# A change to a kernel

A Trainium2 kernel in raw Bass. Each change is traced through the code before it is run; then its result is given, and at the end why.

## The inputs

From the reference program:

~~~python
D_MODEL = 1024
BATCH = 1
SEQ = 1024
DEPTH = 2
DEC_BATCH = 8
DEC_SEQ = 1
PAST_LEN = 8192
PAGE_SIZE = 128
D_MIX = D_MODEL
S5_WIDTH = D_MIX // 4
S5_GROUP = 16
S5_GROUPS = S5_WIDTH // S5_GROUP
S5_STATE = 64
S5_DT_MIN = 1e-3
S5_DT_MAX = 1e-1
MLA_HEADS = 8
MLA_NOPE = 64
MLA_ROPE = 32
MLA_V = 64
MLA_WIDTH = MLA_HEADS * MLA_V
MLA_Q_LORA = D_MODEL // 4
MLA_KV_LORA = D_MODEL // 8
MLA_SCALE = (MLA_NOPE + MLA_ROPE) ** -0.5
ROPE_THETA = 10000.0
GLA_HEADS = 4
GLA_WIDTH = D_MIX - S5_WIDTH - MLA_WIDTH
GLA_DV = GLA_WIDTH // GLA_HEADS
GLA_DK = GLA_DV // 2
GLA_GATE_RANK = 16
GLA_GATE_NORM = 16.0
GLA_CHUNK = 64
D_FF = 11 * D_MODEL // 4
CONV_W = 3
QBLOCK = 128
RMS_EPS = 1e-6
NEG_INF = -1e30
IN_SPLITS = (S5_WIDTH, MLA_Q_LORA, MLA_KV_LORA, MLA_ROPE, GLA_HEADS * GLA_DK, GLA_HEADS * GLA_DK, GLA_WIDTH, GLA_GATE_RANK, GLA_WIDTH)
D_IN = sum(IN_SPLITS)
kernel_name = 'hymba_style_s5_mla_gla_convglu_step'
~~~

The reference program's inputs, by name, type and shape:

~~~text
x_prompt: float32 [1, 1024, 1024]
x_sample: float32 [8, 1, 1024]
cache_mla_ckv: float32 [2, 640, 128, 128]
cache_mla_krope: float32 [2, 640, 128, 32]
page_table: int32 [8, 64]
state_s5: float32 [2, 8, 16, 64, 2]
state_gla: float32 [2, 8, 4, 32, 64]
state_ffn_conv: float32 [2, 8, 2, 2816]
norm_mix_g: float32 [2, 1024]
w_in: float32 [2, 1024, 1456]
s5_a_re: float32 [2, 16, 64]
s5_a_im: float32 [2, 16, 64]
s5_log_dt: float32 [2, 16]
s5_b_re: float32 [2, 16, 64, 16]
s5_b_im: float32 [2, 16, 64, 16]
s5_c_re: float32 [2, 16, 16, 64]
s5_c_im: float32 [2, 16, 16, 64]
s5_d: float32 [2, 256]
s5_w_glu: float32 [2, 256, 256]
s5_b_glu: float32 [2, 256]
mla_q_norm_g: float32 [2, 256]
mla_w_qb: float32 [2, 256, 768]
mla_kv_norm_g: float32 [2, 128]
mla_w_uk: float32 [2, 128, 8, 64]
mla_w_uv: float32 [2, 128, 8, 64]
gla_w_gate: float32 [2, 16, 128]
gla_b_gate: float32 [2, 128]
gla_norm_g: float32 [2, 256]
w_out: float32 [2, 1024, 1024]
norm_ffn_g: float32 [2, 1024]
w_ffn_in: float32 [2, 1024, 5632]
ffn_conv_w: float32 [2, 3, 2816]
ffn_conv_b: float32 [2, 2816]
w_ffn_out: float32 [2, 2816, 1024]
norm_final_g: float32 [1024]
~~~

## The kernel

This version passes the check below. Parts that the changes do not touch are left out, as marked.

~~~python
import math
import concourse.bass as bass
from concourse import mybir
F32 = mybir.dt.float32
F32R = mybir.dt.float32r
I32 = mybir.dt.int32
U32 = mybir.dt.uint32
ALU = mybir.AluOpType
ACT = mybir.ActivationFunctionType
AX = mybir.AxisListType.X
P = 128
D_MODEL = 1024
SEQ = 1024
DEPTH = 2
SAMPLES = 8
PAST_LEN = 8192
PAGE = 128
TOKENS = SEQ + SAMPLES
# ... lines 19 to 24 left out
HEADS, NOPE, ROPE, V_DIM, LATENT, Q_LORA = 8, 64, 32, 64, 128, 256
MLA_SCALE = (NOPE + ROPE) ** -0.5
GLA_HEADS, GLA_DK, GLA_DV, GLA_RANK, GLA_CHUNK = 4, 32, 64, 16, 64
GLA_NORM = 16.0
D_FF = 2816
FT = D_FF // P
# ... lines 31 to 33 left out
KEYS_ROW = 8
QW = P + SAMPLES
KEYS_GROUP = 4
GATHERS = PAST_LEN // (P * KEYS_ROW)
GROUPS = PAST_LEN // (P * KEYS_GROUP)
# ... lines 39 to 49 left out
class Steps:
    def __init__(self, eng, sem, base=0):
        self.eng, self.sem, self.base, self.n = eng, sem, base, 0
    def link(self, ins):
        self.n += 1
        ins.then_inc(self.sem, 1)
        self.eng.wait_ge(self.sem, self.base + self.n)
# ... lines 57 to 59 left out
class Trunk:
    def __init__(self, nc, I, O, scratch):
        self.nc, self.I, self.O, self.scratch = nc, I, O, scratch
# ... lines 63 to 67 left out
        self.big = sb("big", [P, FT * TOKENS])
        self.wring = sb("wring", [P, 3 * D_FF])
        at = lambda name, shape, word, dt=F32R: nc.alloc_sbuf_tensor_at(name, shape, dt, offset=base + 4 * word)
# ... lines 71 to 83 left out
        self.kH = two("kH", [P, 512], (wring_at + 1344, wring_at + 2368))
        self.kL = two("kL", [P, 512], (wring_at + 1856, big_at + 21040))
        self.qpart = at("qpart", [P, SAMPLES * QW + 64], big_at + 21552)
        assert tail + 6 * D_MODEL <= KT * TOKENS + FT * TOKENS + 3 * D_FF
        self.cst = sb("cst", [P, CONST_COLS])
        self.rstd = sb("rstd", [P, TOKENS])
        self.s5par = sb("s5par", [P, 40, S5_GROUPS])
# ... lines 91 to 93 left out
        self.idx_f = sb("idx_f", [P, GATHERS, SAMPLES])
        self.idx_i = sb("idx_i", [P, GATHERS, SAMPLES], I32)
        self.idx_cur = sb("idx_cur", [P, 2, SAMPLES], I32)
        self.small = sb("small", [P, 64])
        self.ps = nc.alloc_psum_tensor("ps", [P, 8, 512], F32)
    def sb(self, name, shape, dt=F32):
        return self.nc.alloc_sbuf_tensor(name, shape, dt)
    def sem(self, name):
        s = self.nc.alloc_semaphore(name)
        self.sems.append(s)
        return s
# ... lines 105 to 108 left out
    def C(self, name, w=None):
        a, n = CONST_AT[name]
        return self.cst[:, a:a + (w or n)]
# ... lines 112 to 120 left out
        last = None
# ... lines 122 to 129 left out
        last = None
        for k, (wh, wl, xh, xl) in enumerate(terms):
# ... lines 132 to 143 left out
        nc, I, ps, xT, big, vec, cst, idx_f = self.nc, self.I, self.ps, self.xT, self.big, self.vec, self.cst, self.idx_f
        ident = self.C("ident", P)
# ... lines 146 to 199 left out
                dve.tensor_scalar(idx_f[:, :, :].rearrange("p g b -> p b g"), page, float(ROWS_PAGE), self.C("row"), ALU.mult, ALU.add).then_inc(z_dve, 1)
    def project(self):
        nc, ps, xT, hc, rstd, wring, s5par = self.nc, self.ps, self.xT, self.hc, self.rstd, self.wring, self.s5par
        L, T, V, C = self.of_layer, self.T, self.V, self.C
# ... lines 204 to 223 left out
        slot = lambda m: wring[:, (m % 4) * D_MODEL:(m % 4 + 1) * D_MODEL].rearrange("p (k c) -> p k c", k=KT)
        w_in = L("w_in").rearrange("(k p) n -> p k n", p=P)
        ones, ident = C("ones"), C("ident", P)
# ... lines 227 to 234 left out
        big = self.big
# ... lines 236 to 405 left out
    def s5(self):
        nc, ps, hc, big = self.nc, self.ps, self.hc, self.big
        L, T, V, C, W, par = self.of_layer, self.T, self.V, self.C, self.W, self.par
        ident, half_swap = C("ident", P), C("half_swap")
# ... lines 410 to 444 left out
        H = [W(2048 + i * 16 * HW, 16 * HW).rearrange("p (g k) -> p g k", g=16) for i in range(2)]
# ... lines 446 to 631 left out
    def gla(self):
        nc, ps, hc, big = self.nc, self.ps, self.hc, self.big
        L, T, V, C, W = self.of_layer, self.T, self.V, self.C, self.W
        ident, gmask, hblock = C("ident", P), C("gla_mask"), C("head_block")
# ... lines 636 to 663 left out
        at = [0]
        def take(n):
            at[0] += n
            return W(at[0] - n, n)
# ... lines 668 to 671 left out
        S = [take(256) for _ in range(RING)]
        um = take(256)
        osb = [take(256) for _ in range(2)]
        sq = take(256)
        st = take(8)
# ... lines 677 to 679 left out
        qs = take(64)
# ... lines 681 to 798 left out
                def spread(n):
                    if n >= 2:
                        act.wait_ge(c_o, n - 1)
                    t = n * P
                    for h in range(GLA_HEADS):
                        act.activation(qe4[n % 2][32 * h:32 * h + 32, h, :], qe[32 * h:32 * h + 32, t:t + P], ACT.Copy)
                    act.activation(qpad[n % 2][:, 0, 0:64], qe[:, t:t + 64], ACT.Copy)
                    act.activation(qpad[n % 2][:, 1, 64:128], qe[:, t + 64:t + 128], ACT.Copy).then_inc(c_pad, 1)
# ... lines 807 to 857 left out
                def back(n):
                    w = P if n < NB else SAMPLES
                    dve.wait_ge(c_o, n + 1)
                    if n >= 2:
                        dve.wait_ge(c_ot, n - 1)
                    o, o4 = osb[n % 2][0:w], osb[n % 2][0:w].rearrange("p (h v) -> p h v", h=4)
                    s.link(dve.tensor_copy(o, ps[0:w, 4 + n % 2, 0:256]))
                    s.link(TT(sq[0:w], o, o, ALU.mult))
                    s.link(dve.tensor_reduce(st[0:w, 0:4], sq[0:w].rearrange("p (h v) -> p h v", h=4), AX, ALU.add))
                    TS(st[0:w, 0:4], st[0:w, 0:4], 1.0 / GLA_DV, EPS, ALU.mult, ALU.add).then_inc(c_var, 1)
                    dve.wait_ge(c_sd, n + 1)
                    s.link(dve.reciprocal(st[0:w, 0:4], st[0:w, 0:4]))
                    TT(o4, o4, st[0:w, 0:4].unsqueeze(2).to_broadcast([w, 4, 64]), ALU.mult).then_inc(c_on, 1)
# ... lines 871 to 887 left out
    def mla_prompt(self):
        nc, ps, hc, rstd, big = self.nc, self.ps, self.hc, self.rstd, self.big
        L, T, V, C, W = self.of_layer, self.T, self.V, self.C, self.W
        ident, ones, swap, causal = C("ident", P), C("ones"), C("rope_swap"), C("causal")
# ... lines 892 to 919 left out
        at = [1344]
        def take(n):
            at[0] += n
            return W(at[0] - n, n)
        wqn, wqr, wuk = ([take(n) for _ in range(2)] for n in (256, 256, P))
        wqn, wqr = ([w.rearrange("p (k c) -> p k c", k=2) for w in ws] for ws in (wqn, wqr))
        wuv = take(HEADS * V_DIM)
# ... lines 927 to 929 left out
        st = W(256, 16)
        self.qs = qs = W(1024, 64).rearrange("p (b h) -> p b h", b=8)
        self.qr = qr = W(1088, 64).rearrange("p (b h) -> p b h", b=8)
        self.ckv_s, self.kpe_s, self.ct_s = W(1184, 8), self.wring[0:ROPE, 1192:1200], self.wring[0:8, 1200:1328]
# ... lines 934 to 937 left out
        keys = [[T(0), T(1)], [T(12), T(13)]]
        query = [[T(14), T(15)], [T(20), T(21)]]
        prob, pT = [T(16), T(17)], [T(18), T(19)]
# ... lines 941 to 972 left out
        with nc.Block() as block:
# ... lines 974 to 1008 left out
            def _(pe):
# ... lines 1010 to 1062 left out
                def scores(u):
                    p, z, q = units[u]
                    if u % NV == 0:
                        drained(pe, step_of[p, 6])
                        drained(pe, step_of[p, 9])
                        pe.wait_ge(d_kp, 4)
                    if u >= 2:
                        pe.wait_ge(e_p, u - 1)
                    n = (q + 1) * P
                    for c in range(0, n, 512):
                        w = min(512, n - c)
                        last = pe.matmul(ps[:, 2 * (u % 2) + c // 512, 0:w], query[p % 2][z][0:KQ, q * P:(q + 1) * P],
                                         keys[p % 2][z][0:KQ, c:c + w], start=True, stop=True)
                    last.then_inc(e_s, 1)
                def transposes(u):
                    p, z, q = units[u]
                    pe.wait_ge(e_p, u + 1)
                    for g in range(banks_of[u]):
                        at = first_bank[u] + g
                        if at >= 2:
                            pe.wait_ge(e_te, at - 1)
                        for kb in range(4 * g, min(4 * g + 4, q + 1)):
                            last = pe.transpose(ps[:, 4 + at % 2, (kb % 4) * P:(kb % 4 + 1) * P], prob[u % 2][:, kb * P:(kb + 1) * P], ident)
                        last.then_inc(e_t, 1)
                def values(u):
                    p, z, q = units[u]
                    pe.wait_ge(e_te, first_bank[u + 1])
                    if u >= 1:
                        pe.wait_ge(e_oe, u)
                    h = 2 * p + z
                    for kb in range(q + 1):
                        last = pe.matmul(ps[:, 6, 0:V_DIM], pT[u % 2][:, kb * P:(kb + 1) * P], vt[:, kb, h * V_DIM:(h + 1) * V_DIM],
                                         start=(kb == 0), stop=(kb == q))
                    last.then_inc(e_o, 1)
# ... lines 1097 to 1126 left out
            def _(act):
# ... lines 1128 to 1159 left out
                def exponentials(u):
                    p, z, q = units[u]
                    act.wait_ge(e_nb, u + 1)
                    if u >= 2:
                        act.wait_ge(e_t, first_bank[u - 1])
                    n = (q + 1) * P
                    act.activation(prob[u % 2][:, 0:n], ps[:, 2 * (u % 2):2 * (u % 2) + 2, :].rearrange("p b n -> p (b n)")[:, 0:n],
                                   ACT.Exp, bias=st[:, u % 2:u % 2 + 1], scale=MLA_SCALE,
                                   accum_out=st[:, 2 + u % 2:3 + u % 2]).then_inc(e_p, 1)
                def output(u):
                    p, z, q = units[u]
                    act.wait_ge(e_r, u + 1)
                    act.wait_ge(e_o, u + 1)
                    act.activation(otok[p % 2][:, q, z * V_DIM:(z + 1) * V_DIM], ps[:, 6, 0:V_DIM], ACT.Copy,
                                   scale=st[:, 4 + u % 2:5 + u % 2]).then_inc(e_oe, 1)
# ... lines 1175 to 1196 left out
            def _(dve):
                TT, TS, STT = dve.tensor_tensor, dve.tensor_scalar, dve.scalar_tensor_tensor
# ... lines 1199 to 1213 left out
                for m in range(2):
                    STT(T(9 + m), T(9 + m), V(V_QN + m), rstd[:, :], ALU.mult, ALU.mult).then_inc(d_n, 1)
                def drain(p, j):
# ... lines 1217 to 1222 left out
                    elif j < 10:
# ... lines 1224 to 1226 left out
                        if j < 6:
                            dve.sem_inc(e_xd, 1)
                        else:
                            for z in range(2):
                                rows = slice(ROPE * z, ROPE * z + ROPE)
                                last = TT(query[w][z][NOPE:KQ, :], cosq[rows], sinq[rows], ALU.add)
                            last.then_inc(e_xd, 1)
                            dve.wait_ge(e_xd, kinds[:k + 1].count("D"))
                            for z in range(2):
                                h = 2 * p + z
                                for i in range(4):
                                    dve.tensor_copy(qr[32 * i:32 * i + 32, :, h:h + 1], query[w][z][NOPE:KQ, SEQ:TOKENS].unsqueeze(2))
                    else:
                        for z in range(2):
                            h = 2 * p + z
                            last = dve.tensor_copy(qs[:, :, h:h + 1], ps[:, bank, z * SAMPLES:(z + 1) * SAMPLES].unsqueeze(2))
                        last.then_inc(e_xd, 1)
                def maxima(u):
                    p, z, q = units[u]
                    n = (q + 1) * P
                    dve.wait_ge(e_s, u + 1)
                    two = ps[:, 2 * (u % 2):2 * (u % 2) + 2, :].rearrange("p b n -> p (b n)")
                    s.link(TT(two[:, n - P:n], two[:, n - P:n], causal, ALU.add))
                    s.link(dve.reduce_max(st[:, 6 + u % 2:7 + u % 2], two[:, 0:n], AX))
                    if u >= 2:
                        dve.wait_ge(e_p, u - 1)
                    TS(st[:, u % 2:u % 2 + 1], st[:, 6 + u % 2:7 + u % 2], -MLA_SCALE, None, ALU.mult).then_inc(e_nb, 1)
                def reciprocals(u):
# ... lines 1255 to 1257 left out
                    dve.reciprocal(st[:, 4 + u % 2:5 + u % 2], st[:, 2 + u % 2:3 + u % 2]).then_inc(e_r, 1)
                def copies(u):
                    p, z, q = units[u]
                    for g in range(banks_of[u]):
                        at = first_bank[u] + g
                        w = (min(4 * g + 4, q + 1) - 4 * g) * P
                        dve.wait_ge(e_t, at + 1)
                        if u >= 2:
                            dve.wait_ge(e_o, u - 1)
                        dve.tensor_copy(pT[u % 2][:, 4 * g * P:4 * g * P + w], ps[:, 4 + at % 2, 0:w]).then_inc(e_te, 1)
                for j in (0, 4, 5, 6, 10):
                    drain(0, j)
                maxima(0)
                maxima(1)
                for t in range(1, QT, 2):
                    dve.wait_ge(e_vm, t + 1)
                    dve.tensor_copy(vt[:, t, :], ps[:, 5, :]).then_inc(e_vd, 1)
                dve.wait_ge(d_out, 64)
                for u in range(NU):
                    p, v = u // NV, u % NV
                    copies(u)
                    reciprocals(u)
                    if u + 2 < NU:
                        maxima(u + 2)
                    if 2 <= v < 2 + NS and p + 1 < PAIRS and STEPS[v - 2] == "D":
                        drain(p + 1, v - 2)
# ... lines 1284 to 1290 stand in the diff
        f_sd = self.sem("f_sd")
        f_q = self.sem("f_q")
# ... lines 1293 to 1354 stand in the diff
                sp.dma_start(wuv, L("mla_w_uv").rearrange("l h n -> l (h n)")).then_inc(f_wuv, 16)
            @block.gpsimd
# ... lines 1357 to 1580 stand in the diff
                    dve.tensor_copy(hc[rows, 2:6, SEQ:TOKENS], v[rows, :, z, :])
    def project_out(self):
        nc, xT, hc, sH, sL = self.nc, self.xT, self.hc, self.streamH, self.streamL
        o_w = self.sem("o_w")
        o_wh = self.sem("o_wh")
        o_wl = self.sem("o_wl")
        o_h = self.sem("o_h")
        o_l = self.sem("o_l")
        o_mm = self.sem("o_mm")
        o_ev = self.sem("o_ev")
        w_out = self.of_layer("w_out").rearrange("(k p) n -> p k n", p=P)
        raw = self.stream_raw[:, :, :].rearrange("p k n -> p (k n)")
        raw = [raw[:, m * D_MODEL:(m + 1) * D_MODEL] for m in range(KT)]
        wH, wL = self.downH, self.downL
        with nc.Block() as block:
            @block.sync
            def _(sp):
                for m in range(KT):
                    sp.dma_start(raw[m].rearrange("p (k c) -> p k c", k=KT), w_out[:, :, m * P:(m + 1) * P]).then_inc(o_w, 16)
# ... lines 1600 to 1612 left out
            def _(act):
                def weights(m):
# ... lines 1615 to 1617 left out
                    act.activation(wH[m % 2][:, :], raw[m], ACT.Copy).then_inc(o_wh, 1)
# ... lines 1619 to 1625 left out
            def _(dve):
                def weights(m):
                    dve.wait_ge(o_wh, m + 1)
                    dve.tensor_tensor(wL[m % 2][:, :], raw[m], wH[m % 2][:, :], ALU.subtract).then_inc(o_wl, 1)
                for k in range(KT):
                    dve.wait_ge(o_h, k + 1)
                    dve.tensor_tensor(sL[:, k, :], hc[:, k, :], sH[:, k, :], ALU.subtract).then_inc(o_l, 1)
                    if k < 2:
                        weights(k)
                for m in range(KT):
# ... lines 1636 to 1638 left out
                    dve.tensor_tensor(n3(xT[:, m, :]), n3(xT[:, m, :]), self.psn(3 * (m % 2)), ALU.add).then_inc(o_ev, 1)
    def ffn(self):
        nc, ps, xT, hc, rstd = self.nc, self.ps, self.xT, self.hc, self.rstd
        L, V, C, vec = self.of_layer, self.V, self.C, self.vec
        ident, ones = C("ident", P), C("ones")
# ... lines 1644 to 1673 left out
        raw = [work[:, i * D_MODEL:(i + 1) * D_MODEL].rearrange("p (k c) -> p k c", k=KT) for i in range(2)]
# ... lines 1675 to 1686 left out
        LINKS = 4
# ... lines 1688 to 1704 left out
        with nc.Block() as block:
# ... lines 1706 to 1827 left out
            def _(dve):
                TT, TS, STT = dve.tensor_tensor, dve.tensor_scalar, dve.scalar_tensor_tensor
# ... lines 1830 to 1850 left out
                def up(i, parity):
                    for t in range(2):
                        f = 2 * i + t
                        last = last_pair(i) and t == 1
                        st = Steps(dve, g_dve, f * LINKS + 1)
# ... lines 1856 to 1891 left out
    def final(self):
        nc, ps, xT, hc, big, rstd = self.nc, self.ps, self.xT, self.hc, self.big, self.rstd
        C, V = self.C, self.V
        ident, ones = C("ident", P), C("ones")
# ... lines 1896 to 1985 left out
    half = ROPE // 2
# ... lines 1987 to 1992 left out
def kernel(**inputs):
# ... lines 1994 to 1999 left out
    I = {n: nc.dram_tensor(f"in_{n}", a.shape, mybir.dt.from_np(a.dtype), kind="ExternalInput").ap() for n, a in arrays.items()}
# ... lines 2001 to 2008 left out
~~~

## The check

Each version is built for the chip and then run in the instruction-level simulator with its race detector on. The run must end, and the outputs must be finite and agree with the reference within bounds. A version can fail by a data race, a semaphore race, a deadlock, NaN or inf, wrong values, a read of memory that it has not written, or a refusal by the build. The simulator fills memory that was never written with NaN and refuses most reads of bytes that still belong to an earlier tile.

## Change 1, to the kernel above

~~~diff
--- before.py
+++ after.py
@@ -1284,7 +1284,7 @@
     def mla_sample(self):
         nc, ps, hc, big = self.nc, self.ps, self.hc, self.big
         L, T, V, C, W = self.of_layer, self.T, self.V, self.C, self.W
-        ident = C("ident", P)
+        ident, ones = C("ident", P), C("ones")
         f_zero = self.sem("f_zero")
         f_wuv = self.sem("f_wuv")
         f_self = self.sem("f_self")
@@ -1293,62 +1293,72 @@
         f_k = [[self.sem(f"f_k{s}_{b}") for b in range(SAMPLES)] for s in range(2)]
         f_idx = self.sem("f_idx")
         f_kt = self.sem("f_kt")
-        f_kh = self.sem("f_kh")
-        f_kte = self.sem("f_kte")
-        f_ls = self.sem("f_ls")
-        f_sa = self.sem("f_sa")
-        f_rl = self.sem("f_rl")
+        f_ke = [self.sem(f"f_ke{i}") for i in range(2)]
         f_rt = self.sem("f_rt")
         f_rte = self.sem("f_rte")
+        f_rs = self.sem("f_rs")
         f_s = self.sem("f_s")
         f_sc = self.sem("f_sc")
+        f_mt = self.sem("f_mt")
+        f_mx = self.sem("f_mx")
+        f_sb = self.sem("f_sb")
+        f_dg = self.sem("f_dg")
         f_nm = self.sem("f_nm")
         f_p = self.sem("f_p")
-        f_pt = self.sem("f_pt")
-        f_pte = self.sem("f_pte")
-        f_pv = self.sem("f_pv")
+        f_v = self.sem("f_v")
+        f_oe = self.sem("f_oe")
+        f_ob = self.sem("f_ob")
         f_oc = self.sem("f_oc")
+        f_me = self.sem("f_me")
+        f_md = self.sem("f_md")
         f_end = self.sem("f_end")
         f_dve = self.sem("f_dve")
-        at = {"big": 0, "wring": 2880}
-        def take(n, where="big"):
+        at = {"big": 0, "wring": 1344}
+        def take(n, where="wring"):
             a = at[where]
             at[where] = a + n
-            assert at[where] <= {"big": 21040, "wring": 3 * D_FF}[where]
+            assert at[where] <= {"big": FT * TOKENS, "wring": 3 * D_FF}[where]
             return (big if where == "big" else self.wring)[:, a:a + n]
-        BW = SAMPLES * SAMPLES + SAMPLES
-        KB = [[take(KEYS_ROW * LATENT) for _ in range(SAMPLES)] for _ in range(2)]
-        RB = [take(SAMPLES * KEYS_ROW * ROPE, w).rearrange("p (b x) -> p b x", b=SAMPLES) for w in ("big", "wring")]
-        kH, kL, qpart = self.kH, self.kL, self.qpart[:, :]
-        low = take(512)[0:64]
-        score = [self.rstd[0:64, i * 512:(i + 1) * 512] for i in range(2)]
-        rord = take(512).rearrange("p (j b c) -> p j b c", j=KEYS_GROUP, c=ROPE)
-        rtb = take(2 * 512)
-        pTp = take(KEYS_GROUP * SAMPLES * BW, "wring").rearrange("p (j x) -> p j x", j=KEYS_GROUP)
-        qrp = take(2 * P).rearrange("p (h x) -> p h x", h=2)
-        prob = [take(512, "wring")[0:64] for _ in range(2)]
+        KB = [[take(KEYS_ROW * LATENT, "big") for _ in range(SAMPLES)] for _ in range(2)]
+        RB = [take(SAMPLES * KEYS_ROW * ROPE, "big").rearrange("p (b x) -> p b x", b=SAMPLES) for _ in range(2)]
+        KBUFS, KBANKS = 4, 3
+        KT_ = [take(512, "big") for _ in range(KBUFS)]
+        rtb = [take(2 * 512) for _ in range(2)]
+        qrb = take(SAMPLES * 32)
+        raw = [take(256) for _ in range(2)]
+        pT = [take(256) for _ in range(2)]
+        diag = [take(P) for _ in range(2)]
+        osb = [take(P) for _ in range(2)]
+        acc = [take(P + 1) for _ in range(2)]
+        selT = take(256)[0:64]
+        sel = take(P).rearrange("p (s r) -> p s r", s=2)
+        selw = take(P).rearrange("p (s r) -> p s r", s=2)
+        selfw = take(64)[0:64]
+        mine = take(P + 1)[0:64]
         out = take(P)[0:64]
-        wuv = self.s5par[:, :, :].rearrange("p a b -> p (a b)")[:, 0:HEADS * V_DIM]
         oT = take(64)
         px = take(8)[0:64]
         pxT = take(64)[0:8]
-        st = take(16)[0:64]
-        m = [st[:, 0:1], st[:, 1:2]]
-        nm = [st[:, 2:3], st[:, 3:4]]
-        alpha = [st[:, 4:5], st[:, 5:6]]
-        rs = [st[:, 6:7], st[:, 7:8]]
-        lsum, mx = st[:, 8:9], st[:, 9:10]
-        own = lambda t, b: t[:, b * 64:b * 64 + 64]
-        qhigh = qpart[:, 0:SAMPLES * QW].rearrange("p (b x) -> p b x", b=SAMPLES)[:, :, 0:SAMPLES]
-        qlow = qpart[:, 64:64 + SAMPLES * QW].rearrange("p (b x) -> p b x", b=SAMPLES)[:, :, 0:SAMPLES]
-        KBANKS = 3
-        last_use = (7, 8, 6)
-        GR = GROUPS
-        TURNS = GR // 4 - 1
-        def place(i, n):
-            return 4 * i + n, n % 2, n // 2 % 2, n % 2, i + n // 4
+        row = take(64)[0:1]
+        rowx = take(256)[0:1]
+        st = take(32)
+        wuv = self.s5par[:, :, :].rearrange("p a b -> p (a b)")[:, 0:HEADS * V_DIM]
+        m = [[st[:, 2 * z + i:2 * z + i + 1] for i in range(2)] for z in range(2)]
+        nb = [st[:, 4 + i:5 + i] for i in range(2)]
+        alpha = [st[:, 6 + i:7 + i] for i in range(2)]
+        mx = st[:, 8:9]
+        wl, nbl = [st[:, 10 + z:11 + z] for z in range(2)], [st[:, 12 + z:13 + z] for z in range(2)]
+        mine_max, mine_nb, mine_w, total = (st[0:64, 14 + i:15 + i] for i in range(4))
+        q_of = lambda b: self.qs[:, b, :]
+        GR = 2 * GATHERS
         ckv_rows = self.I["cache_mla_ckv"].rearrange("l n (q s) c -> (l n q) (s c)", s=KEYS_ROW)
         krope_rows = self.I["cache_mla_krope"].rearrange("l n (q s) c -> (l n q) (s c)", s=KEYS_ROW)
+        def place(g):
+            n, z = g // 2, g % 2
+            return n % 2, n // 2, [4 * z + i for i in range(4)]
+        def lanes(c, i, j=None):
+            a = c * P + i * 32
+            return slice(a, a + 32) if j is None else slice(a + 8 * j, a + 8 * j + 8)
         with nc.Block() as block:
             @block.sync
             def _(sp):
@@ -1357,224 +1367,290 @@
             def _(pool):
                 pool.tensor_copy(self.idx_i[:, :, :], self.idx_f[:, :, :]).then_inc(f_idx, 1)
                 pool.wait_ge(f_idx, 1)
-                pool.tensor_scalar(self.idx_f[:, :, :], self.idx_f[:, :, :], float(ckv_rows.shape[0] // DEPTH), None, ALU.add)
-                def gather(n, slot, first):
-                    if not first:
-                        pool.wait_ge(f_sc, 2 * n - 2)
-                    pool.tensor_copy(self.idx_cur[:, slot, :].unsqueeze(1), self.idx_i[:, bass.ds(n, 1), :]).then_inc(f_idx, 1)
-                    pool.wait_ge(f_idx, n + 2)
+                for n in range(GATHERS):
+                    slot = n % 2
                     for b in range(SAMPLES):
-                        if not first:
-                            used = pool.to_reg(16 * (n - 1) + (b + 1))
-                            pool.wait_ge(f_idx, 1)
-                            pool.wait_ge(f_pv, used)
-                        at = bass.IndirectOffsetOnAxis(self.idx_cur[:, slot, b:b + 1].bitcast(U32), 0)
+                        if n >= 2:
+                            g = 2 * (n - 2) + b // 4
+                            pool.wait_ge(f_v, 4 * g + b % 4 + 1)
+                        at = bass.IndirectOffsetOnAxis(self.idx_i[:, n, b:b + 1].bitcast(U32), 0)
                         pool.indirect_dma_start(KB[slot][b], None, ckv_rows, at).then_inc(f_k[slot][b], 16)
                         pool.indirect_dma_start(RB[slot][:, b, :], None, krope_rows, at).then_inc(f_k[slot][b], 16)
-                gather(0, 0, True)
-                gather(1, 1, True)
-                with pool.Fori(0, GATHERS // 2 - 1) as i:
-                    gather(2 * i + 2, 0, False)
-                    gather(2 * i + 3, 1, False)
+                pool.tensor_scalar(self.idx_f[:, :, :], self.idx_f[:, :, :], float(ckv_rows.shape[0] // DEPTH), None, ALU.add)
             @block.tensor
             def _(pe):
+                def rotary(g, r):
+                    slot, turn, samples = place(g)
+                    for b in samples[2 * r:2 * r + 2]:
+                        pe.wait_ge(f_k[slot][b], 32 * turn + 32)
+                    if g or r:
+                        pe.wait_ge(f_rte, 2 * g + r)
+                    for x in range(4):
+                        b, c = samples[2 * r + x // 2], x % 2
+                        last = pe.transpose(ps[:, 3, x * P:(x + 1) * P], RB[slot][:, b, c * P:(c + 1) * P], ident)
+                    last.then_inc(f_rt, 1)
+                def latent(g, q):
+                    slot, turn, samples = place(g)
+                    b, c, at = samples[q // 2], q % 2, 8 * g + q
+                    pe.wait_ge(f_k[slot][b], 32 * turn + 32)
+                    if at >= KBANKS:
+                        pe.wait_ge(f_ke[(at - KBANKS) % 2], (at - KBANKS) // 2 + 1)
+                    for j in range(4):
+                        last = pe.transpose(ps[:, at % KBANKS, j * P:(j + 1) * P], KB[slot][b][:, (4 * c + j) * P:(4 * c + j + 1) * P], ident)
+                    last.then_inc(f_kt, 1)
+                def rotary_scores(g):
+                    samples = place(g)[2]
+                    pe.wait_ge(f_rte, 2 * g + 2)
+                    if g >= 2:
+                        pe.wait_ge(f_sc, g - 1)
+                    for i in range(4):
+                        for c in range(2):
+                            keys = rtb[g % 2][:, (2 * i + c) * P:(2 * i + c + 1) * P]
+                            last = pe.matmul(ps[:, 4 + g % 2, lanes(c, i)], keys, qrb[:, samples[i] * 32:samples[i] * 32 + 32],
+                                             start=(i == 0 and c == 0), stop=False)
+                    last.then_inc(f_rs, 1)
+                def scores(g, q):
+                    i, c, at = q // 2, q % 2, 8 * g + q
+                    b = place(g)[2][i]
+                    pe.wait_ge(f_ke[at % 2], at // 2 + 1)
+                    for j in range(4):
+                        last = pe.matmul(ps[:, 4 + g % 2, lanes(c, i, j)], KT_[at % KBUFS][:, j * P:(j + 1) * P], q_of(b),
+                                         start=False, stop=(q == 7 and j == 3))
+                    last.then_inc(f_s, 1)
+                def turned(g):
+                    pe.wait_ge(f_sc, g + 1)
+                    if g >= 2:
+                        pe.wait_ge(f_oc, g - 1)
+                    for c in range(2):
+                        last = pe.transpose(ps[:, 6, c * P:(c + 1) * P], raw[g % 2][:, c * P:(c + 1) * P], ident)
+                    last.then_inc(f_mt, 1)
+                def lowered(g):
+                    pe.wait_ge(f_dg, g + 1)
+                    pe.matmul(ps[:, 6, 0:P], ones, diag[g % 2], start=True, stop=True).then_inc(f_nm, 1)
+                def values(g, i):
+                    slot, _, samples = place(g)
+                    if i == 0:
+                        pe.wait_ge(f_p, g + 1)
+                        if g >= 1:
+                            pe.wait_ge(f_oe, g)
+                    for j in range(4):
+                        for c in range(2):
+                            keys = KB[slot][samples[i]][:, (4 * c + j) * P:(4 * c + j + 1) * P]
+                            last = pe.matmul(ps[:, 7, lanes(0, i, j)], keys, pT[g % 2][:, lanes(c, i, j)],
+                                             start=(i == 0 and j == 0 and c == 0), stop=(i == 3 and j == 3 and c == 1))
+                    last.then_inc(f_v, 1)
+                def back(g):
+                    pe.wait_ge(f_oe, g + 1)
+                    pe.wait_ge(f_sb, min(g + 2, GR))
+                    if g >= 1:
+                        pe.wait_ge(f_oc, g)
+                    for c in range(2):
+                        pe.matmul(ps[:, 6, 384:385], pT[g % 2][:, c * P:(c + 1) * P], ones[:, 0:1], start=(c == 0), stop=(c == 1))
+                    pe.transpose(ps[:, 6, 256:384], osb[g % 2], ident).then_inc(f_ob, 1)
                 x = ps[0:64, 4, 0:SAMPLES]
                 pe.matmul(x, W(1024, 64), self.ckv_s, start=True, stop=False)
                 pe.matmul(x, W(1088, 64)[0:ROPE], self.kpe_s, start=False, stop=True).then_inc(f_self, 1)
+                pe.wait_ge(f_sd, 1)
+                pe.transpose(ps[0:8, 6, 0:64], px, ident[0:64, 0:64])
+                for z in range(2):
+                    pe.matmul(ps[:, 5, z:z + 1], selT[:, z * P:(z + 1) * P], mine_max, start=True, stop=True)
+                    last = pe.transpose(ps[:, 7, z * 64:z * 64 + 64], selT[:, z * P:(z + 1) * P], ident[0:64, 0:64])
+                last.then_inc(f_self, 1)
+                pe.wait_ge(f_sd, 2)
+                pe.matmul(ps[0:64, 6, 128:256], pxT, self.ct_s, start=True, stop=True).then_inc(f_self, 1)
                 pe.wait_ge(f_sd, 3)
-                pe.transpose(ps[0:8, 6, 0:64], px, ident[0:64, 0:64]).then_inc(f_self, 1)
-                pe.wait_ge(f_sd, 4)
-                pe.matmul(ps[0:64, 7, 0:P], pxT, self.ct_s, start=True, stop=True).then_inc(f_self, 1)
-                pe.wait_ge(f_sd, 5)
-                pe.wait_ge(f_q, 2)
-                def turn_over(i, n):
-                    g, slot = place(i, n)[:2]
-                    made, free = pe.to_reg(g + 3), pe.to_reg(g + 1)
-                    pe.wait_ge(f_q, 2)
-                    pe.wait_ge(f_p, made)
-                    pe.wait_ge(f_pte, free)
-                    for j in range(KEYS_GROUP):
-                        last = pe.transpose(ps[:, 6, j * 64:(j + 1) * 64], prob[slot][:, j * P:(j + 1) * P], ident[0:64, 0:64])
-                    last.then_inc(f_pt, 1)
-                def scores(i, n):
-                    g, slot, k, half, r = place(i, n)
-                    def transposes(b):
-                        pe.wait_ge(f_k[k][b], 32 * r + 32)
-                        pe.wait_ge(f_kte, 8 * g + (last_use[b] if b < KBANKS else 8 + b + 1 - KBANKS))
-                        for j in range(KEYS_GROUP):
-                            key = KEYS_GROUP * half + j
-                            last = pe.transpose(ps[:, b % KBANKS, j * P:(j + 1) * P], KB[k][b][:, key * P:(key + 1) * P], ident)
-                        last.then_inc(f_kt, 1)
-                        if b % 4 == 3:
-                            h = b // 4
-                            pe.wait_ge(f_rte, 2 * g + (h + 1))
-                            pe.wait_ge(f_rl, 2 * g + (h + 1))
-                            for j in range(KEYS_GROUP):
-                                last = pe.transpose(ps[:, 3, j * P:(j + 1) * P], rord[:, j, :, :].rearrange("p b c -> p (b c)"), ident)
-                            last.then_inc(f_rt, 1)
-                    for b in range(KBANKS):
-                        transposes(b)
-                    pe.wait_ge(f_sa, g + 1)
-                    for b in range(SAMPLES):
-                        pe.wait_ge(f_kte, 8 * g + (b + 9))
-                        pe.matmul(ps[:, 4 + slot, :], qpart[:, b * P:(b + 1) * P], kH[b % 2][:, :], start=(b == 0), stop=False)
-                        pe.matmul(ps[:, 4 + slot, :], qpart[:, b * P:(b + 1) * P], kL[b % 2][:, :], start=False, stop=False).then_inc(f_s, 1)
-                        if b + KBANKS < SAMPLES:
-                            transposes(b + KBANKS)
-                    if not (isinstance(i, int) and i == 0 and n == 0):
-                        turn_over(i, n - 1)
-                    for h in range(2):
-                        pe.wait_ge(f_rte, 2 * g + (h + 2))
-                        last = pe.matmul(ps[:, 4 + slot, :], qrp[:, h, :], rtb[:, h * 512:(h + 1) * 512], start=False, stop=(h == 1))
-                    last.then_inc(f_sc, 1)
-                def values(i, n):
-                    g, slot, k, half, _ = place(i, n)
-                    pe.wait_ge(f_pte, g + 2)
-                    pe.wait_ge(f_oc, g + 1)
-                    for b in range(SAMPLES):
-                        for j in range(KEYS_GROUP):
-                            key = KEYS_GROUP * half + j
-                            last = pe.matmul(ps[0:64, 7, 0:P], own(pTp[:, j, :], b), KB[k][b][:, key * P:(key + 1) * P],
-                                             start=(b == 0 and j == 0), stop=(b == SAMPLES - 1 and j == KEYS_GROUP - 1))
-                        last.then_inc(f_pv, 1)
-                scores(0, 0)
-                with pe.Fori(0, TURNS) as i:
-                    for n in range(1, 5):
-                        scores(i, n)
-                        values(i, n - 1)
-                for n in range(1, 4):
-                    scores(TURNS, n)
-                    values(TURNS, n - 1)
-                turn_over(TURNS, 3)
-                values(TURNS, 3)
-                pe.wait_ge(f_end, 1)
-                pe.transpose(ps[:, 6, 0:64], out, ident[0:64, 0:64]).then_inc(f_self, 1)
+                pe.wait_ge(f_q, 1)
+                for q in range(KBANKS):
+                    latent(0, q)
+                rotary(0, 0)
+                rotary(0, 1)
+                for g in range(GR + 1):
+                    more, late = g < GR, g >= 1
+                    if more:
+                        rotary_scores(g)
+                    for q in range(8):
+                        if more:
+                            scores(g, q)
+                            nxt = 8 * g + q + KBANKS
+                            if nxt < 8 * GR:
+                                latent(nxt // 8, nxt % 8)
+                        if late:
+                            if q == 0:
+                                turned(g - 1)
+                            if q == 2:
+                                lowered(g - 1)
+                            if q == 4 and g >= 2:
+                                back(g - 2)
+                            if q in (4, 5, 6):
+                                values(g - 1, q - 4)
+                            if q == 6:
+                                values(g - 1, 3)
+                        if g + 1 < GR and q in (4, 6):
+                            rotary(g + 1, q // 2 - 2)
+                back(GR - 1)
+                pe.wait_ge(f_oc, GR)
+                for z in range(2):
+                    last = pe.matmul(ps[0:1, 0, z * P:(z + 1) * P], m[z][1], ident, start=True, stop=True)
+                last.then_inc(f_me, 1)
+                pe.wait_ge(f_md, 2)
+                pe.matmul(ps[0:64, 1, 2:3], row, ones[0:1, 0:1], start=True, stop=True)
+                for z in range(2):
+                    last = pe.matmul(ps[:, 1, z:z + 1], rowx[:, z * P:(z + 1) * P], ones[0:1, 0:1], start=True, stop=True)
+                last.then_inc(f_me, 1)
+                pe.wait_ge(f_md, 4)
+                for z in range(2):
+                    pe.matmul(ps[0:64, 2, 0:P + 1], selw[:, z, :], acc[z], start=(z == 0), stop=False)
+                pe.matmul(ps[0:64, 2, 0:P + 1], selfw, mine, start=False, stop=True).then_inc(f_me, 1)
                 pe.wait_ge(f_end, 2)
+                pe.transpose(ps[:, 6, 0:64], out, ident[0:64, 0:64]).then_inc(f_me, 1)
+                pe.wait_ge(f_end, 3)
                 pe.wait_ge(f_wuv, 16)
                 for h in range(HEADS):
                     last = pe.matmul(ps[:, 5, h * 8:h * 8 + 8], wuv[:, (h // 2) * P:(h // 2 + 1) * P], oT[:, h:64:8], start=True, stop=True)
-                last.then_inc(f_self, 1)
+                last.then_inc(f_me, 1)
             @block.scalar
             def _(act):
-                act.wait_ge(f_sd, 2)
-                act.activation(px, px, ACT.Exp, bias=nm[1], scale=MLA_SCALE, accum_out=lsum).then_inc(f_sd, 1)
-                def keys(g):
-                    for b in range(SAMPLES):
-                        act.wait_ge(f_kt, 8 * g + (b + 1))
-                        act.wait_ge(f_s, 8 * g + (b + 1))
-                        act.activation(kH[b % 2][:, :], ps[:, b % KBANKS, :], ACT.Copy).then_inc(f_kh, 1)
-                def low_scores(g, slot):
-                    act.wait_ge(f_sc, g + 2)
-                    act.wait_ge(f_sa, g + 2)
-                    act.activation(low, ps[64:128, 4 + slot, :], ACT.Copy).then_inc(f_ls, 1)
-                def exponentials(g, slot):
-                    act.wait_ge(f_nm, g + 1)
-                    act.wait_ge(f_pt, g + 1)
-                    act.activation(alpha[slot], m[1 - slot], ACT.Exp, bias=nm[slot])
-                    act.activation(prob[slot], score[slot], ACT.Exp, bias=nm[slot], scale=MLA_SCALE,
-                                   accum_out=rs[slot]).then_inc(f_p, 1)
-                with act.Fori(0, GR // 2) as i:
-                    for slot in range(2):
-                        keys(2 * i + slot)
-                        low_scores(2 * i + slot, slot)
-                        exponentials(2 * i + slot, slot)
-                act.wait_ge(f_self, 4)
+                def key(at):
+                    act.wait_ge(f_kt, at + 1)
+                    if at >= KBUFS:
+                        act.wait_ge(f_s, at + 1 - KBUFS)
+                    act.activation(KT_[at % KBUFS], ps[:, at % KBANKS, :], ACT.Copy).then_inc(f_ke[0], 1)
+                def scores(g):
+                    act.wait_ge(f_s, 8 * g + 8)
+                    act.activation(raw[g % 2], ps[:, 4 + g % 2, 0:256], ACT.Copy).then_inc(f_sc, 1)
+                def exponentials(g):
+                    act.wait_ge(f_dg, g + 1)
+                    if g >= 2:
+                        act.wait_ge(f_oc, g - 1)
+                    act.activation(alpha[g % 2], m[g % 2][1 - g // 2 % 2], ACT.Exp, bias=nb[g % 2], scale=MLA_SCALE)
+                    act.wait_ge(f_sb, g + 1)
+                    if g >= 2:
+                        act.wait_ge(f_ob, g - 1)
+                    act.activation(pT[g % 2], raw[g % 2], ACT.Exp, scale=MLA_SCALE).then_inc(f_p, 1)
+                def output(g):
+                    act.wait_ge(f_v, 4 * g + 4)
+                    if g >= 2:
+                        act.wait_ge(f_ob, g - 1)
+                    act.activation(osb[g % 2], ps[:, 7, 0:P], ACT.Copy).then_inc(f_oe, 1)
+                key(0)
+                key(2)
+                for g in range(GR + 1):
+                    if g >= 1:
+                        scores(g - 1)
+                    if g < GR:
+                        key(8 * g + 4)
+                    if g >= 1:
+                        exponentials(g - 1)
+                    if g < GR:
+                        key(8 * g + 6)
+                    if g + 1 < GR:
+                        key(8 * g + 8)
+                    if g >= 1:
+                        output(g - 1)
+                    if g + 1 < GR:
+                        key(8 * g + 10)
+                act.wait_ge(f_md, 3)
+                act.activation(mine_w, mine_max, ACT.Exp, bias=mine_nb, scale=MLA_SCALE)
+                for z in range(2):
+                    last = act.activation(wl[z], m[z][1], ACT.Exp, bias=nbl[z], scale=MLA_SCALE)
+                last.then_inc(f_end, 1)
+                act.wait_ge(f_me, 4)
                 act.activation(oT, ps[:, 6, 0:64], ACT.Copy).then_inc(f_end, 1)
             @block.vector
             def _(dve):
                 TT, TS, STT = dve.tensor_tensor, dve.tensor_scalar, dve.scalar_tensor_tensor
-                for sem, n in ((f_kte, 8), (f_rte, 1), (f_s, 2), (f_sc, 1), (f_sa, 2), (f_p, 2), (f_pt, 2), (f_pte, 1), (f_pv, 8), (f_oc, 1)):
-                    dve.sem_inc(sem, n)
                 s = Steps(dve, f_dve)
-                for t in (pTp, qpart.bitcast(F32), qrp):
+                for t in (qrb, acc[0], acc[1]):
                     last = dve.memset(t, 0.0)
+                dve.memset(mine[:, P:P + 1], 1.0)
                 last.then_inc(f_zero, 1)
+                for z in range(2):
+                    src = ident[0:64, 32 * z:32 * z + 32].rearrange("p (i h) -> p i h", h=8).unsqueeze(2).to_broadcast([64, 4, 4, 8])
+                    dve.tensor_copy(selT[:, z * P:(z + 1) * P].rearrange("p (i j h) -> p i j h", i=4, j=4), src)
                 dve.wait_ge(f_self, 1)
                 s.link(TT(px, ps[0:64, 4, 0:SAMPLES], C("self_mask")[0:64], ALU.add))
-                s.link(dve.reduce_max(mx, px, AX))
-                TS(m[1], mx, MLA_SCALE, None, ALU.mult).then_inc(f_sd, 1)
-                TS(nm[1], mx, -MLA_SCALE, None, ALU.mult).then_inc(f_sd, 1)
+                s.link(dve.reduce_max(mine_max, px, AX))
+                TS(px, px, mine_max, None, ALU.is_ge).then_inc(f_sd, 1)
                 dve.wait_ge(f_self, 2)
                 dve.tensor_copy(pxT, ps[0:8, 6, 0:64]).then_inc(f_sd, 1)
+                for z in range(2):
+                    dve.tensor_copy(m[z][1], ps[:, 5, z:z + 1])
+                    dve.tensor_copy(sel[:, z, :], ps[:, 7, z * 64:z * 64 + 64])
                 dve.wait_ge(f_self, 3)
-                dve.tensor_copy(out, ps[0:64, 7, 0:P]).then_inc(f_sd, 1)
+                dve.tensor_copy(mine[:, 0:P], ps[0:64, 6, 128:256]).then_inc(f_sd, 1)
                 dve.wait_ge(f_zero, 1)
-                s.link(dve.tensor_copy(qhigh, self.qs))
-                TT(qlow, self.qs, qhigh, ALU.subtract).then_inc(f_q, 1)
-                for b in range(SAMPLES):
-                    rows = slice(ROPE * (b % 4), ROPE * (b % 4 + 1))
-                    last = dve.tensor_copy(qrp[rows, b // 4, 8 * b:8 * b + 8], self.qr[rows, b, :])
+                for j in range(4):
+                    rows = slice(ROPE * j, ROPE * j + ROPE)
+                    last = dve.tensor_copy(qrb[rows].rearrange("p (b j h) -> p j b h", j=4, h=8)[:, j], self.qr[rows, :, :])
                 last.then_inc(f_q, 1)
-                dve.wait_ge(f_sd, 5)
-                def reorder(i, n, h):
-                    g, _, k, half, r = place(i, n)
-                    for b in range(4 * h, 4 * h + 4):
-                        dve.wait_ge(f_k[k][b], 32 * r + 32)
-                    if not (isinstance(g, int) and g == 0 and h == 0):
-                        dve.wait_ge(f_rt, 2 * g + h)
-                    keys = RB[k][:, 4 * h:4 * h + 4, :].rearrange("p b (z j c) -> p z j b c", z=2, j=KEYS_GROUP)
-                    dve.tensor_copy(rord, keys[:, half]).then_inc(f_rl, 1)
-                def rotary(g, h):
-                    dve.wait_ge(f_rt, 2 * g + (h + 1))
-                    dve.wait_ge(f_sc, g + 1)
-                    dve.tensor_copy(rtb[:, h * 512:(h + 1) * 512], ps[:, 3, :]).then_inc(f_rte, 1)
-                def low_key(g, b):
-                    dve.wait_ge(f_kh, 8 * g + (b + 1))
-                    TT(kL[b % 2][:, :], ps[:, b % KBANKS, :], kH[b % 2][:, :], ALU.subtract).then_inc(f_kte, 1)
-                def keys(i, n):
-                    g = place(i, n)[0]
-                    for b in range(SAMPLES):
-                        if b % 4 == 0:
-                            reorder(i, n, b // 4)
-                        low_key(g, b)
-                        if b % 4 == 3:
-                            rotary(g, b // 4)
-                def maxima(g, slot, s):
-                    dve.wait_ge(f_ls, g + 1)
+                def rotary(g, r):
+                    dve.wait_ge(f_rt, 2 * g + r + 1)
+                    if g >= 2:
+                        dve.wait_ge(f_rs, g - 1)
+                    dve.tensor_copy(rtb[g % 2][:, r * 512:(r + 1) * 512], ps[:, 3, :]).then_inc(f_rte, 1)
+                def key(at):
+                    dve.wait_ge(f_kt, at + 1)
+                    if at >= KBUFS:
+                        dve.wait_ge(f_s, at + 1 - KBUFS)
+                    dve.tensor_copy(KT_[at % KBUFS], ps[:, at % KBANKS, :]).then_inc(f_ke[1], 1)
+                def maxima(g):
+                    new, old = m[g % 2][g // 2 % 2], m[g % 2][1 - g // 2 % 2]
+                    dve.wait_ge(f_mt, g + 1)
+                    if g >= 2:
+                        dve.wait_ge(f_p, g - 1)
+                        dve.wait_ge(f_nm, g - 1)
+                    dve.reduce_max(mx, ps[:, 6, 0:256], AX).then_inc(f_mx, 1)
+                    dve.wait_ge(f_mx, g + 1)
+                    s.link(TS(new, mx, old, None, ALU.max))
+                    TS(nb[g % 2], new, -MLA_SCALE, None, ALU.mult)
+                    TS(diag[g % 2], ident, new, -1.0, ALU.mult, ALU.mult).then_inc(f_dg, 1)
+                def lower(g):
+                    dve.wait_ge(f_nm, g + 1)
+                    both = raw[g % 2].rearrange("p (c x) -> p c x", c=2)
+                    TT(both, both, ps[:, 6, 0:P].unsqueeze(1).to_broadcast([P, 2, P]), ALU.add).then_inc(f_sb, 1)
+                def update(g):
                     dve.wait_ge(f_p, g + 1)
-                    TT(score[slot], ps[0:64, 4 + slot, :], low, ALU.add).then_inc(f_sa, 1)
-                    dve.wait_ge(f_sa, g + 3)
-                    s.link(dve.reduce_max(mx, score[slot], AX))
-                    s.link(TS(m[slot], mx, MLA_SCALE, m[1 - slot], ALU.mult, ALU.max))
-                    TS(nm[slot], m[slot], -1.0, None, ALU.mult).then_inc(f_nm, 1)
-                def spread(g):
-                    dve.wait_ge(f_pt, g + 3)
-                    dve.wait_ge(f_pv, 8 * g + 8)
-                    dst = pTp.rearrange("p j (b x) -> p j b x", b=SAMPLES)[:, :, :, 0:SAMPLES]
-                    dve.tensor_copy(dst, ps[:, 6, 0:256].rearrange("p (j b h) -> p j b h", j=KEYS_GROUP, b=SAMPLES)).then_inc(f_pte, 1)
-                def sums(g, slot, s):
-                    dve.wait_ge(f_p, g + 3)
-                    s.link(STT(lsum, lsum, alpha[slot], rs[slot], ALU.mult, ALU.add))
-                def update(g, slot):
-                    dve.wait_ge(f_pv, 8 * g + 16)
-                    STT(out, out, alpha[slot], ps[0:64, 7, 0:P], ALU.mult, ALU.add).then_inc(f_oc, 1)
-                    dve.wait_ge(f_oc, g + 2)
-                def group(i, n, s):
-                    g, slot = place(i, n)[:2]
-                    keys(i, n)
-                    spread(g - 1)
-                    maxima(g, slot, s)
-                    sums(g, slot, s)
-                    update(g - 1, 1 - slot)
-                FIRST = s.n
-                s = Steps(dve, f_dve, FIRST)
-                keys(0, 0)
-                maxima(0, 0, s)
-                sums(0, 0, s)
-                FIRST += s.n
-                with dve.Fori(0, TURNS) as i:
-                    s = Steps(dve, f_dve, i * 12 + FIRST)
-                    for n in range(1, 5):
-                        group(i, n, s)
-                assert s.n == 12
-                s = Steps(dve, f_dve, FIRST + 12 * TURNS)
-                for n in range(1, 4):
-                    group(TURNS, n, s)
-                spread(GR - 1)
-                update(GR - 1, 1)
-                s.link(dve.reciprocal(lsum, lsum))
-                TS(out, out, lsum, None, ALU.mult).then_inc(f_end, 1)
-                dve.wait_ge(f_self, 5)
+                    dve.wait_ge(f_ob, g + 1)
+                    STT(acc[g % 2], acc[g % 2], alpha[g % 2], ps[:, 6, 256:385], ALU.mult, ALU.add).then_inc(f_oc, 1)
+                key(1)
+                rotary(0, 0)
+                rotary(0, 1)
+                for g in range(GR + 1):
+                    if g < GR:
+                        key(8 * g + 3)
+                    if g >= 1:
+                        maxima(g - 1)
+                    if g < GR:
+                        key(8 * g + 5)
+                    if g >= 1:
+                        lower(g - 1)
+                    if g < GR:
+                        key(8 * g + 7)
+                    if g + 1 < GR:
+                        rotary(g + 1, 0)
+                    if g >= 2:
+                        update(g - 2)
+                    if g + 1 < GR:
+                        key(8 * g + 9)
+                        rotary(g + 1, 1)
+                update(GR - 1)
+                dve.wait_ge(f_me, 1)
+                top = ps[0:1, 0, 0:256].rearrange("p (x j h) -> p x h j", j=4, h=8)
+                dve.reduce_max(row.rearrange("p (x h) -> p x h", h=8), top, AX).then_inc(f_md, 1)
+                dve.wait_ge(f_md, 1)
+                dve.tensor_copy(rowx.rearrange("p (x j h) -> p x j h", j=4, h=8),
+                                row.rearrange("p (x h) -> p x h", h=8).unsqueeze(2).to_broadcast([1, 8, 4, 8])).then_inc(f_md, 1)
+                dve.wait_ge(f_me, 2)
+                TS(mine_nb, ps[0:64, 1, 2:3], -MLA_SCALE, None, ALU.mult)
+                TS(st[:, 12:14], ps[:, 1, 0:2], -MLA_SCALE, None, ALU.mult).then_inc(f_md, 1)
+                dve.wait_ge(f_end, 1)
+                for z in range(2):
+                    TS(selw[:, z, :], sel[:, z, :], wl[z], None, ALU.mult)
+                TS(selfw, ident[0:64, 0:64], mine_w, None, ALU.mult).then_inc(f_md, 1)
+                dve.wait_ge(f_me, 3)
+                s.link(dve.reciprocal(total, ps[0:64, 2, P:P + 1]))
+                TS(out, ps[0:64, 2, 0:P], total, None, ALU.mult).then_inc(f_end, 1)
+                dve.wait_ge(f_me, 5)
                 v = ps[:, 5, 0:64].rearrange("p (t z b) -> p t z b", z=2, b=8)
                 for z in range(2):
                     rows = slice(64 * z, 64 * z + 64)
~~~

### Trace

1. The diff, in order.
   - `ones` is added beside `ident`. Semaphores are replaced: `f_ke[2]`, `f_rs`, `f_mt`, `f_mx`, `f_sb`, `f_dg`, `f_v`, `f_oe`, `f_ob`, `f_me`, `f_md` come in.
   - Layout: `big` holds KB, RB and four `KT_`; `wring` from 1344 holds the rest; kH, kL and qpart are unused.
   - Pool: the loop is unrolled and reads `idx_i` directly; the `idx_f` step moves last.
   - PE: keys become stationary; banks 0-2 hold latent transposes, 3 rotary, 4/5 scores, 6 turned/lowered/back, 7 values; a final merge is added.
   - ACT: even key copies, raw scores, exponentials, output.
   - DVE: odd key copies, rotary, maxima, lower, update, merge.

2. Space. `big`: 16384 + 4096 + 2048 = 22528 words against 22·1032 = 22704. `wring`: 1344 + 2048 + 256 + 512 + 512 + 256 + 256 + 258 + 256 + 128 + 128 + 64 + 129 + 128 + 64 + 8 + 64 + 64 + 256 + 32 = 6763 against 8448. qs, qr and the self rows end at word 1328, below 1344. Both fit, with no overlap.

3. Setup. `mine_max` is linked before `TS(px, px, mine_max, None, ALU.is_ge)`, and that write gives `f_sd` 1. `selT` precedes it on DVE. PE then writes banks 5, 6 and 7 and gives `f_self` 2. DVE copies pxT (`f_sd` 2), then m and sel; PE's next write is bank 6 while DVE reads 5 and 7. `f_sd` 3 covers those reads. `is_ge` gives one-hot rows if the mask leaves one column, matching exp(0)=1 with weight column `mine[:, P]` = 1. The memset of that column carries no increment, but later DVE increments precede PE's read.

4. Are qrb and m visible? The qrb zeros are waited through `f_zero` before the block copies. `m[z][1]` is a pointer scalar in `maxima(0)`, and the Trainium skill's VectorE page warns that this is read stale without a wait. PE waits `f_q` 1, then increments `f_kt`, and DVE waits on that in `key(1)`, so the chain closes it.

5. Score indices. Transposing RB chunk c puts (j, rope) on partitions; `qrb` is block diagonal in j; the output is `lanes(c, i)` with columns (j, h). Latent scores add at `lanes(c, i, j)`. Only i=0,c=0 uses start. By the Trainium skill's PSUM page, start clears the whole bank's bits, so other rotary columns overwrite and later latent matmuls accumulate. Values do the same in bank 7: first write per lane with c=0, then c=1 adds.

6. Key ring. For at=3, PE waits `f_ke[0]` ≥ 1, which is key 0 leaving bank 0. For at=8g+q+3 it waits on key 8g+q, which `scores(g, q)` has already required. `key(at)` waits `f_s` ≥ at−3, freeing `KT_[at % 4]`. ACT handles evens and DVE odds in order; each semaphore has one incrementer. Last: at=127 needs `f_ke[1]` ≥ 64, and DVE makes 64 odd copies.

7. Deadlock test, g=0. ACT does keys 0,2,4,6,8,10; DVE 1, rotary twice, 3,5,7, rotary, 9, rotary. PE issues latent 7 at q=4 before `rotary(1, 0)`, and latent 9 at q=6 before `rotary(1, 1)`. This agrees with DVE's order.
   Middle, g=5: `turned(4)` needs `f_sc` 5; ACT reaches `scores(4)` after key 42, whose latent was issued at g=4, q=7. `lowered(4)` at q=2 needs DVE's maxima, behind key 43 from q=0. DVE's key 45 comes from q=2 ahead of lowered. `back(3)` at q=4 needs `lower(4)`, output 3 and update 2, all reachable. `values(4, 0)` needs `exponentials(4)`, before key 46, which scores need only at q=6. Output 4 needs `values(4, 3)` at q=6, before key 50, latent at q=7. No cycle.
   Last, g=16: `turned`, `lowered`, `back(14)`, values, then `back(15)`, with `f_sb` capped at 16.

8. Can PE write bank 6 under a DVE read? `turned(1)` has no `f_oc` wait. It waits `f_sc` 2, and ACT issues `scores(1)` after `exponentials(0)`, which waited `f_sb` 1, so `lower(0)` is finished. For g≥2, `f_oc` g−1 comes after `lower(g-1)` on DVE and covers update g−2. `lowered(g)` waits `f_dg`, after the reduce. `back(g)` waits `f_sb` g+2 and `f_oc` g. All three regions are guarded by bank.

9. Reused buffers. raw: `exponentials(g-2)` waits for lower, which follows turned; its own read of raw is covered because `scores(g)` waits `f_s` 8g+8, from matmuls that PE issued after `values(g-2, 0)` had waited `f_p` g−1. pT and osb wait `f_ob` g−1. alpha waits `f_oc` g−1. m and nb wait `f_p` g−1, and diag `f_nm` g−1. rtb waits `f_rs` g−1. Bank 3 waits `f_rte`, banks 4/5 `f_sc`, bank 7 `f_oe`. For acc, a same-engine read after write, `f_p` g+1 implies ACT waited `f_oc` g−1.

10. Gathers. n=2,b=0 waits `f_v` ≥ 1; b=4 waits ≥ 5; n=7,b=7 needs group 11, count 48. PE first uses gather n in iteration 2n−1; values of 2n−3 run in 2n−2. Rotary and latent reads are earlier on PE. `f_k` is waited at its full 32 per turn, and reuse is ordered after those waits. `idx_i` is not rewritten during the DMAs.

11. Numerics. `diag` is ident·new·(−1), and `ones` times it gives −new per lane column, if `ones` is a 128×128 block of 1.0; that constant is in left-out lines. Its name and the new use `ones[0:1, 0:1]` suggest it. new/old alternate by g//2; groups 14 and 15 write `m[z][1]`, the index the merge reads. alpha is exp(scale·(old−new)).

12. Merge. The row of 256 as (x j h) reduces over j to 64 maxima, including the self score; row and rowx are ordered through `f_md` 1 and 2. `f_md` 3 gates ACT, `f_end` 1 gates selw, `f_md` 4 gates the matmuls, `f_me` 3 the reciprocal, which is linked. `f_end` goes ACT, DVE, ACT, each ordered by the chain. `f_me` ends at 5. Banks 0-2 were drained by keys that scores required.

13. Operands: each VectorE instruction has one PSUM tensor input, GpSimd touches no PSUM, and matmul sides are fp32. The semaphore count grows by four; the total is left out.

14. No fault follows from the printed lines. The riskiest access is `turned(1)` overwriting bank 6 without an `f_oc` wait, closed by `act.wait_ge(f_sb, g + 1)` ahead of `scores(1)`. The remaining doubt is the hidden `ones` block and the semaphore total. The forecast is a pass.

Verdict before the run: it passes the check (chance of passing: 82 in 100).

### Result

The version passed the check. It also gave the right result on a Trainium2 chip.

## Why change 1 passed

A near version failed with a data race:

~~~text
RaceCondition: Single-core race (core 0)
WRITE(wring) without proper synchronization with prior op READ(wring) which is PE instruction #3390, but this WRITE is only synchronized with PE instructions through #3389.
Prior Instruction I-8595 :  PE Matmult wait:S[f_end]>=1 out=[dt.float32@ps_set+3072:[[4096, 128], [1, 64]]] in=[dt.float32@cst_set:[[2187, 64], [1, 64]], dt.float32@wring_set+6147:[[8448, 64], [1, 128]]] start_tensor_calc=True stop_tensor_calc=True is_transpose=True tile_size=(64, 128) tile_position=(0, 0)  update:S[f_me]++1
[cut]
~~~

From that version to this one:

~~~diff
--- before.py
+++ after.py
@@ -1502,7 +1502,7 @@
                     pe.matmul(ps[0:64, 2, 0:P + 1], selw[:, z, :], acc[z], start=(z == 0), stop=False)
                 pe.matmul(ps[0:64, 2, 0:P + 1], selfw, mine, start=False, stop=True).then_inc(f_me, 1)
-                pe.wait_ge(f_end, 1)
+                pe.wait_ge(f_end, 2)
                 pe.transpose(ps[:, 6, 0:64], out, ident[0:64, 0:64]).then_inc(f_me, 1)
-                pe.wait_ge(f_end, 2)
+                pe.wait_ge(f_end, 3)
                 pe.wait_ge(f_wuv, 16)
                 for h in range(HEADS):
~~~

The easiest place to break is the tail of the merge, where `f_end` counts increments from two engines. ACT gives 1 after the `wl` exponentials, DVE gives 2 with `TS(out, ps[0:64, 2, 0:P], total, None, ALU.mult)`, and ACT gives 3 with the copy to `oT`. Each increment is ordered behind the one before by `f_md`, `f_me` and `f_end` waits. PE reads `out` only after `pe.wait_ge(f_end, 2)`, and reads `oT` only after `pe.wait_ge(f_end, 3)`.

The near version waited for 1 before `pe.transpose(ps[:, 6, 0:64], out, ident[0:64, 0:64])`. Value 1 says only that ACT's weights are ready. The message names PE #3390, a transpose with `wait:S[f_end]>=1` that reads `wring_set+6147`. The `take` calls put `out` at word 6147: `mine` starts at 6018 and holds 129 words. The unsynchronised write is not printed; it is likely DVE's scaling into `out`, which waits `f_me` 3, an increment of the preceding merge matmul and not of the transpose.

The rule comes from the code and the message: for a count to guard a read, it must include the producer's own increment or a later one that proves the write complete. With 2, the transpose follows the write, and `f_me` 4 then gates ACT's copy.

The trace in hindsight. The forecast was right. Step 12 decided the place where the near version broke: it ordered the `f_end` increments as ACT, DVE, ACT and put `f_me` 3 before the reciprocal. It did not quote PE's waits for 2 and 3, so the exact guard of `out` is only partly closed. Steps 6 to 10 close the rings, bank 6 and the gathers, and their counts recompute: 64 odd copies and `f_v` 48 at the last gather. So do step 2's 22528 and 6763 words.



Step 11 rested on a left-out constant, the `ones` block, and step 3 on the left-out `self_mask`; step 13 left the semaphore total open. The right result settles that the hidden constants serve, and the build that the semaphores suffice.

To carry over. When a merge tail lets two engines raise one semaphore in turn, list which instruction gives each value, and check that every reader waits for the value its own producer gives, or a later one that proves the write complete, as with `out` at 2 and `oT` at 3.
